# Final output stage: the last transposed tile is divided over two PSUM banks and shared between ScalarE squares and VectorE gain multiplies

A Trainium2 kernel in raw Bass, reviewed for correctness before it was run.

## The reference

~~~python
import jax, jax.numpy as jnp
from jax import lax
import numpy as np
D_MODEL = 1024
BATCH = 1
SEQ = 512
DEPTH = 1
CHUNK = 64
RWKV_HEADS = 16
RWKV_HEAD_DIM = 64
RWKV_DIM = RWKV_HEADS * RWKV_HEAD_DIM
DECAY_LORA = 64
ICL_LORA = 64
GATE_LORA = 128
RWKV_COLS = 3 * RWKV_DIM + DECAY_LORA + ICL_LORA + GATE_LORA
RWKV_SPLITS = (RWKV_DIM, 2 * RWKV_DIM, 3 * RWKV_DIM, 3 * RWKV_DIM + DECAY_LORA, 3 * RWKV_DIM + DECAY_LORA + ICL_LORA)
GN_EPS = 64e-5
ATT_HQ = 16
ATT_HKV = 4
ATT_GROUP = ATT_HQ // ATT_HKV
ATT_DH = 64
WINDOW = 128
WINDOW_CHUNKS = WINDOW // CHUNK
Q_COLS = ATT_HQ * ATT_DH
KV_COLS = ATT_HKV * ATT_DH
QKV_COLS = Q_COLS + 2 * KV_COLS
N_BRANCH = 2
GATE_COLS = N_BRANCH * D_MODEL
IN_COLS = RWKV_COLS + QKV_COLS + GATE_COLS
D_FF = 2816
CONV_WIDTH = 3
RMS_EPS = 1e-6
NEG_INF = -1e30
kernel_name = 'hybrid_rwkv7_swa_sink_convffn'
def rmsnorm(x, g):
    xf = x.astype(jnp.float32)
    y = xf * lax.rsqrt(jnp.mean(xf * xf, axis=-1, keepdims=True) + RMS_EPS)
    return (y * g.astype(jnp.float32)).astype(x.dtype)
def token_shift(z):
    return jnp.pad(z[:, :-1], ((0, 0), (1, 0), (0, 0)))
def rwkv7_time_mix(z, mu, w0, w2, a0, a2, g2, k_k, k_a, r_k, lnx_w, lnx_b):
    B, T, _ = z.shape
    f32 = jnp.float32
    z = z + (token_shift(z) - z) * mu
    r, k, v, zw, za, zg = jnp.split(z, RWKV_SPLITS, axis=-1)
    w_log = -jax.nn.softplus(-(w0 + jnp.tanh(zw) @ w2).astype(f32)) - 0.5
    decay = jnp.exp(-jnp.exp(w_log))
    a = jax.nn.sigmoid((a0 + za @ a2).astype(f32))
    g = jax.nn.sigmoid(zg) @ g2
    def heads(t):
        return t.reshape(B, T, RWKV_HEADS, RWKV_HEAD_DIM)
    kf = k.astype(f32)
    kk = heads(kf * k_k.astype(f32))
    kk = kk / jnp.maximum(jnp.sqrt(jnp.sum(kk * kk, axis=-1, keepdims=True)), 1e-12)
    k_mod = kf * (1.0 + (a - 1.0) * k_a.astype(f32))
    rh, wh, kh, vh, ah = heads(r.astype(f32)), heads(decay), heads(k_mod), heads(v.astype(f32)), heads(a)
    def tm(t):
        return jnp.swapaxes(t, 0, 1)
    def step(S, inp):
        r_t, w_t, k_t, v_t, aa_t, bb_t = inp
        sa = jnp.einsum('bhvk,bhk->bhv', S, aa_t)
        S = S * w_t[:, :, None, :] + sa[..., None] * bb_t[:, :, None, :] + v_t[..., None] * k_t[:, :, None, :]
        y_t = jnp.einsum('bhvk,bhk->bhv', S, r_t)
        return S, y_t
    S0 = jnp.zeros((B, RWKV_HEADS, RWKV_HEAD_DIM, RWKV_HEAD_DIM), f32)
    _, y = lax.scan(step, S0, (tm(rh), tm(wh), tm(kh), tm(vh), tm(-kk), tm(kk * ah)))
    y = tm(y)
    mean = jnp.mean(y, axis=-1, keepdims=True)
    var = jnp.mean(jnp.square(y - mean), axis=-1, keepdims=True)
    y = (y - mean) * lax.rsqrt(var + GN_EPS)
    y = y.reshape(B, T, RWKV_DIM) * lnx_w.astype(f32) + lnx_b.astype(f32)
    bonus = jnp.sum(rh * kh * r_k.astype(f32), axis=-1, keepdims=True) * vh
    y = (y + bonus.reshape(B, T, RWKV_DIM)) * g.astype(f32)
    return y.astype(z.dtype)
def window_sink_attention(q, k, v, sink):
    B, T, _ = q.shape
    f32 = jnp.float32
    n_chunks = T // CHUNK
    qb = q.reshape(B, n_chunks, CHUNK, ATT_HKV, ATT_GROUP, ATT_DH).astype(f32)
    kb = k.reshape(B, n_chunks, CHUNK, ATT_HKV, ATT_DH).astype(f32)
    vb = v.reshape(B, n_chunks, CHUNK, ATT_HKV, ATT_DH).astype(f32)
    pad = ((0, 0), (WINDOW_CHUNKS - 1, 0), (0, 0), (0, 0), (0, 0))
    kp = jnp.pad(kb, pad)
    vp = jnp.pad(vb, pad)
    keys = jnp.concatenate([kp[:, i:i + n_chunks] for i in range(WINDOW_CHUNKS)], axis=2)
    vals = jnp.concatenate([vp[:, i:i + n_chunks] for i in range(WINDOW_CHUNKS)], axis=2)
    key_chunk = (jnp.arange(n_chunks)[:, None] - (WINDOW_CHUNKS - 1)
                 + jnp.repeat(jnp.arange(WINDOW_CHUNKS), CHUNK)[None, :])
    valid = key_chunk >= 0
    s = jnp.einsum('bcqhgd,bckhd->bchgqk', qb, keys) * (ATT_DH ** -0.5)
    s = jnp.where(valid[None, :, None, None, None, :], s, NEG_INF)
    sink_logit = jnp.broadcast_to(sink.astype(f32).reshape(ATT_HKV, ATT_GROUP)[None, None, :, :, None, None],
                                  s.shape[:-1] + (1,))
    p = jax.nn.softmax(jnp.concatenate([s, sink_logit], axis=-1), axis=-1)[..., :-1]
    o = jnp.einsum('bchgqk,bckhd->bcqhgd', p, vals)
    return o.reshape(B, T, Q_COLS).astype(q.dtype)
def conv_ffn(h, w_up, conv_w, conv_b, w_down):
    T = h.shape[1]
    u = h @ w_up
    up = jnp.pad(u, ((0, 0), (CONV_WIDTH - 1, 0), (0, 0)))
    c = conv_b + sum(conv_w[i] * up[:, i:i + T] for i in range(CONV_WIDTH))
    gate, val = jnp.split(c, 2, axis=-1)
    return (jax.nn.silu(gate) * val) @ w_down
def setup_inputs(seed: int = 0) -> dict:
    key = jax.random.key(seed)
    ks = jax.random.split(key, 32)
    f32 = jnp.float32
    L = DEPTH
    def nrm(k, shape, scale):
        return jax.random.normal(k, shape, f32) * scale
    return {
        'x': nrm(ks[0], (BATCH, SEQ, D_MODEL), 1.0),
        'norm1_g': 1.0 + nrm(ks[1], (L, D_MODEL), 0.05),
        'w_in': nrm(ks[2], (L, D_MODEL, IN_COLS), D_MODEL ** -0.5),
        'rwkv_mu': jax.random.uniform(ks[3], (L, RWKV_COLS), f32),
        'w0': jax.random.uniform(ks[4], (L, RWKV_DIM), f32, -6.0, 0.0),
        'w2': nrm(ks[5], (L, DECAY_LORA, RWKV_DIM), 0.1),
        'a0': nrm(ks[6], (L, RWKV_DIM), 0.5),
        'a2': nrm(ks[7], (L, ICL_LORA, RWKV_DIM), ICL_LORA ** -0.5),
        'g2': nrm(ks[8], (L, GATE_LORA, RWKV_DIM), GATE_LORA ** -0.5),
        'k_k': 0.85 + nrm(ks[9], (L, RWKV_DIM), 0.05),
        'k_a': 1.0 + nrm(ks[10], (L, RWKV_DIM), 0.05),
        'r_k': nrm(ks[11], (L, RWKV_HEADS, RWKV_HEAD_DIM), 0.1),
        'lnx_w': 1.0 + nrm(ks[12], (L, RWKV_DIM), 0.05),
        'lnx_b': nrm(ks[13], (L, RWKV_DIM), 0.02),
        'b_qkv': nrm(ks[14], (L, QKV_COLS), 0.02),
        'attn_sink': nrm(ks[15], (L, ATT_HQ), 1.0),
        'gate_b': nrm(ks[16], (L, GATE_COLS), 0.1),
        'w_proj_a': nrm(ks[17], (L, RWKV_DIM, D_MODEL), RWKV_DIM ** -0.5),
        'w_proj_b': nrm(ks[18], (L, Q_COLS, D_MODEL), Q_COLS ** -0.5),
        'w_out': nrm(ks[19], (L, D_MODEL, D_MODEL), D_MODEL ** -0.5),
        'norm2_g': 1.0 + nrm(ks[20], (L, D_MODEL), 0.05),
        'w_up': nrm(ks[21], (L, D_MODEL, 2 * D_FF), D_MODEL ** -0.5),
        'conv_w': nrm(ks[22], (L, CONV_WIDTH, 2 * D_FF), CONV_WIDTH ** -0.5),
        'conv_b': nrm(ks[23], (L, 2 * D_FF), 0.02),
        'w_down': nrm(ks[24], (L, D_FF, D_MODEL), D_FF ** -0.5),
        'normf_g': 1.0 + nrm(ks[25], (D_MODEL,), 0.05),
    }
def reference(x, norm1_g, w_in, rwkv_mu, w0, w2, a0, a2, g2, k_k, k_a, r_k, lnx_w, lnx_b,
              b_qkv, attn_sink, gate_b, w_proj_a, w_proj_b, w_out, norm2_g, w_up, conv_w,
              conv_b, w_down, normf_g):
    for l in range(DEPTH):
        h = rmsnorm(x, norm1_g[l])
        z = h @ w_in[l]
        z_rwkv, z_qkv, z_gate = jnp.split(z, (RWKV_COLS, RWKV_COLS + QKV_COLS), axis=-1)
        z_qkv = z_qkv + b_qkv[l]
        q, k, v = jnp.split(z_qkv, (Q_COLS, Q_COLS + KV_COLS), axis=-1)
        gates = jax.nn.sigmoid(z_gate + gate_b[l])
        g_a, g_b = jnp.split(gates, N_BRANCH, axis=-1)
        y_a = rwkv7_time_mix(z_rwkv, rwkv_mu[l], w0[l], w2[l], a0[l], a2[l], g2[l],
                             k_k[l], k_a[l], r_k[l], lnx_w[l], lnx_b[l]) @ w_proj_a[l]
        y_b = window_sink_attention(q, k, v, attn_sink[l]) @ w_proj_b[l]
        x = x + (g_a * y_a + g_b * y_b) @ w_out[l]
        x = x + conv_ffn(rmsnorm(x, norm2_g[l]), w_up[l], conv_w[l], conv_b[l], w_down[l])
    return rmsnorm(x, normf_g)
_drawn_inputs = setup_inputs
def setup_inputs(seed=0):
    import zlib
    import numpy as np
    out = dict(_drawn_inputs(seed))
    spreads = {}
    factors = {'w2': 4.484,
     'k_k': 4.216,
     'k_a': 3.26,
     'lnx_w': 3.757,
     'lnx_b': 8.0,
     'b_qkv': 4.393,
     'attn_sink': 8.0,
     'gate_b': 4.425,
     'conv_b': 4.033}
    for name, (base, spread) in spreads.items():
        noise = np.random.default_rng([zlib.crc32(name.encode()), seed]).standard_normal(out[name].shape)
        drawn = base * np.exp(spread * noise) if base else spread * noise
        out[name] = __import__('jax').numpy.asarray(drawn.astype(out[name].dtype))
    for name, factor in factors.items():
        out[name] = (out[name] * factor).astype(out[name].dtype)
    return out
~~~

## The kernel before

This version failed with a data race:

~~~text
PsumBankConflict: PSUM bank conflict (core 0): Activation READ(ps3) and the earlier DVE READ(ps3) both use PSUM bank 3, partitions 0-31, and nothing orders them: the earlier instruction is DVE instruction #1113 and engine Activation is only synchronized with DVE instructions through #1112. Two engines may not access one 2048-byte PSUM bank within the same 32-partition quadrant at the same time, reads included and whether or not their bytes overlap (here partitions 0-127 on DVE and 0-127 on Activation): the bank is one single-ported RAM per partition and the hardware does not arbitrate. On trn2 the NEFF runs to completion and NRT reports TRAINIUM_NC_ERROR_TYPE_PSUM_COLLISION (NRT_EXEC_COMPLETED_WITH_ERR, code 1004), a colliding read can return corrupted data and a colliding Activation or DVE write is mostly dropped; measured for every pairing of a PE write, an Activation read or write and a DVE read or write in one block, clean across quadrants and across banks. Order the two with a semaphore wait, or put them on different banks. (neuron-cc's scheduler fences such pairs, in a pass concourse does not run; Tile serializes the accesses to each PSUM bank.)
Prior Instruction I-4506 : DVE TensorTensor wait:S[y_t]>=8 out=[dt.float32@yt_127_set+896:[[4096, 128], [1024, 4], [1, 128]]] in=[dt.float32@ps3_set:[[512, 128], [1, 512]], dt.float32@gf_126_set+896:[[1024, 128], [0, 4], [1, 128]]] op=AluOpType.mult  update:S[y_gained]++1
[cut]
~~~

Parts that the change does not touch are left out, as marked.

~~~python
from contextlib import ExitStack, contextmanager
import numpy as np
import concourse.bass as bass
from concourse import mybir
F32 = mybir.dt.float32
F32R = mybir.dt.float32r
F16 = mybir.dt.float16
U32 = mybir.dt.uint32
ALU = mybir.AluOpType
ACT = mybir.ActivationFunctionType
AX = mybir.AxisListType.X
P = 128
T = 512
D = 1024
KT = D // P
NT = T // P
C = 128
HD = 64
PAIRS = 8
DFF = 2816
FT = DFF // P
RW = 3328
QKV = 1536
AC = 64
LEVELS = 7
CHUNK_TILE = (3, 6, 9, 11, 13, 16, 18, 21)
HALF_EXP = float(-0.5 * np.exp(-0.5))
NEG = -1e30
RAW, HL = 4, 2
N_AUX, N_QKV, N_RKV, N_GATE, N_PROJ, N_OUT, N_UP = 0, 2, 14, 38, 54, 70, 78
N_DOWN = N_UP + 2 * FT
N_END = N_DOWN + 3 * KT
DOWN_K = (8, 8, FT - 16)
PARAMS, N_PAR = {}, 0
# ... lines 35 to 39 left out
PAR_ROWS = (126, 88, 88)
# ... lines 41 to 55 left out
def build(nc, x, norm1_g, w_in, rwkv_mu, w0, w2, a0, a2, g2, k_k, k_a, r_k, lnx_w, lnx_b,
          b_qkv, attn_sink, gate_b, w_proj_a, w_proj_b, w_out, norm2_g, w_up, conv_w,
          conv_b, w_down, normf_g, out):
    with ExitStack() as ctx:
        def sb(name, shape, dt=F32):
            return ctx.enter_context(nc.sbuf_tensor(name, shape, dt))
        def sem(name):
            return ctx.enter_context(nc.semaphore(name))
# ... lines 64 to 93 left out
        K = 1024
        def size(shape, dt):
            return (int(np.prod(shape[1:])) * (2 if dt == F16 else 4) + 31) // 32 * 32
        def at(off, name, shape, dt=F32):
            assert off + size(shape, dt) <= arena_bytes, name
# ... lines 99 to 107 left out
        XHL, ZR, QR, KVR = 0, 32 * K, 80 * K, 96 * K
        WR = KVR + 2 * 2 * (T + AC) * 4
# ... lines 110 to 129 left out
        PREP = WR + 15 * K + 128
# ... lines 131 to 182 left out
        ot = at(X1 + 16 * K, "ot", [P, 2, T])
        junk2 = at(X1 + 23 * K, "junk2", [P, NT, P])
        ysums = at(X1 + 22 * K, "ysums", [P, NT, KT])
        xnh = at(XHL, "xnh", [P, KT, T], F32R)
        xnl = at(XHL + 16 * K, "xnl", [P, KT, T], F32R)
        cg = at(X1 + 22 * K, "cg", [P, T])
        cv = at(X1 + 24 * K, "cv", [P, T])
        gf = at(X1 + 26 * K, "gf", [P, D])
        yt = at(XHL, "yt", [P, NT, D])
        gates = nc.dram_tensor("gates_scratch", (16, P, T), F32, kind="Internal").ap()
        attn = nc.dram_tensor("attn_scratch", (P, KT, T), F32, kind="Internal").ap()
        ps = [ctx.enter_context(nc.psum_tensor(f"ps{b}", [P, T], F32)) for b in range(8)]
# ... lines 195 to 278 left out
        var_ps = sem("var_ps")
        std_ready = sem("std_ready")
        vex_ready = sem("vex_ready")
        rstd_ps = sem("rstd_ps")
        bonus_ps = sem("bonus_ps")
        gmul_ps = sem("gmul_ps")
        yh_ready = sem("yh_ready")
        yl_ready = sem("yl_ready")
        mix_ready = sem("mix_ready")
        mh_ready = sem("mh_ready")
        ml_ready = sem("ml_ready")
        xblk_in = [sem(f"xblk_in{b}") for b in range(2)]
        sq1_ready = sem("sq1_ready")
        acc_ready = sem("acc_ready")
        tot_ps = sem("tot_ps")
        rms_ready = sem("rms_ready")
        rms_ps = sem("rms_ps")
        rs_ready = sem("rs_ready")
        conv_done = sem("conv_done")
        xnh_ready = sem("xnh_ready")
        xnl_ready = sem("xnl_ready")
        silu_ready = sem("silu_ready")
        h_ready = sem("h_ready")
        hh_ready = sem("hh_ready")
        hl_ready = sem("hl_ready")
        gf_in = sem("gf_in")
        y_t = sem("y_t")
        y_gained = sem("y_gained")
        ysum_ready = sem("ysum_ready")
        y_sq = sem("y_sq")
        y_rms = sem("y_rms")
        out_ready = [sem(f"out_ready{e}") for e in range(2)]
        stored = sem("stored")
        w_in_v = w_in[0].rearrange("(k p) c -> p k c", p=P)
        w_up_v = w_up[0].rearrange("(k p) c -> p k c", p=P)
        w_down_v = w_down[0].rearrange("(k p) c -> p k c", p=P)
        w_out_v = w_out[0].rearrange("(k p) c -> p k c", p=P)
        w_pa_v = w_proj_a[0].rearrange("(k p) c -> p k c", p=P)
        w_pb_v = w_proj_b[0].rearrange("(h k p) c -> h p k c", h=2, p=HD)
        w_q_v = w_in[0, :, RW:RW + D].rearrange("(k p) (h t c) -> h p k t c", p=P, h=2, c=HD)
        w_k_v = w_in[0, :, RW + D:RW + QKV].rearrange("(k p) (b h t c) -> b h p k t c", p=P, b=2,
                                                      h=2, c=HD)
        x_v = x[0].rearrange("(j p) c -> p j c", p=P)
        out_v = out[0].rearrange("(j p) c -> p j c", p=P)
        def flat(ap):
            return ap.rearrange("p a b -> p (a b)")
        def low_half(t, lv):
            return t.rearrange("p (x b c) -> p x b c", b=2, c=1 << lv)[:, :, 0, :]
        def high_half(t, lv):
            return t.rearrange("p (x b c) -> p x b c", b=2, c=1 << lv)[:, :, 1, :]
        def load_values(n, b):
            return (n - b) * 8 + 32
        block = ctx.enter_context(nc.Block())
        @block.sync
        def _(sp):
            def load(n, b, pieces, reuse=True):
                if reuse:
                    sp.wait_ge(w_lo, n - 3)
                for dst, src in pieces:
                    sp.dma_start(dst, src).then_inc(loaded[b], 16)
            def by_k(b, src, kn=KT):
# ... lines 340 to 373 left out
            with sp.Fori(0, 4) as i:
                for u in range(4):
                    b = (2 + u) % RAW
                    cols = bass.ts(i * 2 + u // 2, P)
                    if u % 2:
                        pieces = by_k(b, w_pa_v[:, :, cols])
                    else:
                        pieces = [(raw[0:HD, b], w_pb_v[0][:, :, cols]),
                                  (raw[HD:P, b], w_pb_v[1][:, :, cols])]
# ... lines 383 to 398 left out
            for j in range(NT):
                for part in range(2 if j == 0 else 1):
                    cols = slice(part * (D // 2), (part + 1) * (D // 2)) if j == 0 else slice(0, D)
                    sp.wait_ge(out_ready[j % 2], 1 if j == 1 else j + part if j else part + 1)
                    sp.dma_start(out_v[:, j, cols], yt[:, j, cols]).then_inc(stored, 16)
            sp.wait_ge(stored, 16 * (NT + 1))
        @block.gpsimd
        def _(pool):
# ... lines 407 to 435 left out
            for b in range(2):
                for u in range(4):
                    g, ii = divmod(u, 2)
                    src = sv[b][g][ii:ii + 1].to_broadcast([HD, 2])
                    pool.dma_start(sink[b * HD:(b + 1) * HD, 2 * u:2 * u + 2], src,
                                   allow_slow_non_contiguous=True).then_inc(misc_in, 16)
# ... lines 442 to 470 left out
            def attention_out(c):
                pool.wait_ge(o_done, c + 1)
                cols = slice(c * AC, (c + 1) * AC)
                pool.dma_start(attn[:, :, cols], q[:, :, cols]).then_inc(q_stored, 16)
            def gate_out(t):
# ... lines 476 to 485 left out
            def attention_back(i):
                if i < 3:
                    pool.wait_ge(pair_done, 2 * i + 2)
                else:
                    pool.wait_ge(xf_ready, 2 * PAIRS)
                dst = qb[:, 2 * i:2 * i + 2, :] if i < 3 else q67[:, :, :]
                pool.dma_start(dst, attn[:, 2 * i:2 * i + 2, :]).then_inc(q_back[i], 16)
            for c in range(6):
# ... lines 494 to 535 left out
            with pool.Fori(0, 3) as i:
                for u in range(2):
                    pool.wait_ge(slot_done, i * 2 + N_OUT + u + 1)
                    pool.dma_start(xblk[:, u], x_v[:, :, bass.ts(i * 2 + 2 + u, P)])\
                        .then_inc(xblk_in[u], 16)
            pool.dma_start(gf[:, :], normf_g.rearrange("(o n) -> o n", o=1).to_broadcast([P, D]))\
                .then_inc(gf_in, 16)
            pool.wait_ge(gf_in, 16)
        @block.scalar
        def _(act):
# ... lines 546 to 553 left out
            for name, src in (("g1", norm1_g[0]), ("gn2", norm2_g[0]), ("mu", rwkv_mu[0]),
                              ("w0", w0[0]), ("a0", a0[0]), ("kk", k_k[0]), ("bg", gate_b[0])):
                o, n = PARAMS[name]
                act.dma_start(rows[o:o + n, 0, :], src.rearrange("(n p) -> n p", p=P))\
                    .then_inc(g1_in if name == "g1" else rows_in, 16)
            act.wait_ge(consts, 1)
            table(ACT.Sqrt)
# ... lines 561 to 579 left out
            def keep(dst, n, bank, mt):
                act.wait_ge(slot_done, n + 1)
                act.activation(dst, ps[bank][:, :], ACT.Copy, scale=omu[:, mt:mt + 1] if
                               isinstance(mt, int) else omu[:, bass.ds(mt, 1)]).then_inc(half_read, 1)
            act.wait_ge(consts, 2)
            act.wait_ge(par_ready, 2)
# ... lines 586 to 646 left out
            def exponentials_of(n):
# ... lines 648 to 650 left out
                act.activation(e[:, :, 0:1], cum[:, :, C // 2 - 1:C // 2], ACT.Exp, scale=-1.0)
                act.activation(em[:, :].unsqueeze(2), cum[:, :, C // 2 - 1:C // 2], ACT.Exp)
                act.activation(ei[:, :], t0[:, :], ACT.Exp, scale=-1.0).then_inc(exps_ready, 1)
                table(ACT.Sqrt)
            def norm_square(d):
                act.wait_ge(out_ps, d + 1)
                act.activation(ysq[:, :], ps[6][:, :], ACT.Square).then_inc(ysq_ready, 1)
                act.activation(ysb[:, :], ps[6][:, :], ACT.Copy, scale=pcol("lw", d))\
                    .then_inc(y_scaled, 1)
# ... lines 660 to 799 left out
            def projections(i, first=False):
                for u in range(4):
# ... lines 802 to 808 left out
                    if u % 2:
                        act.wait_ge(mix_ready, m + 1)
                        act.activation(mh[:, bass.ds(m, 1), :], ta[:, u // 2, :].unsqueeze(1),
                                       ACT.Copy).then_inc(mh_ready, 1)
            projections(0, first=True)
            with act.Fori(1, 4) as i:
                projections(i)
            with act.Fori(0, 2) as i:
                for u in range(4):
# ... lines 818 to 821 left out
                    act.wait_ge(acc_ready, m + 1)
                    act.activation(sq1[:, 0, :], ps[u % 2][:, :], ACT.Square)\
                        .then_inc(sq1_ready, 1)
                    act.activation(xnh[:, bass.ds(m, 1), :], ps[u % 2][:, :], ACT.Copy,
# ... lines 826 to 836 left out
            with act.Fori(0, FT // 2) as i:
                for u in range(4):
                    n, j = i * 4 + N_UP + u, i * 2 + u // 2
                    split(n + 2, u % RAW, u % 2)
                    act.wait_ge(ps_free, n + 1)
                    c, half = (cg, cv)[u % 2], (u % 2) * FT
                    act.activation(c[:, :], sq1[:, u % 2, :], ACT.Identity,
                                   scale=par[:, bass.ds(j + (PARAMS["cw2"][0] + half), 1)],
                                   bias=par[:, bass.ds(j + (PARAMS["cb"][0] + half), 1)])\
                        .then_inc(half_read, 1)
                    act.wait_ge(conv_done, i * 4 + u + 1)
                    if u % 2 == 0:
                        act.activation(cg[:, :], cg[:, :], ACT.Silu).then_inc(silu_ready, 1)
                    else:
                        act.wait_ge(h_ready, j + 1)
                        act.activation(hh[:, bass.ds(j, 1), :], cv[:, :], ACT.Copy)\
                            .then_inc(hh_ready, 1)
            def squares(t):
                act.wait_ge(y_t, t + 1)
                if t:
                    act.wait_ge(y_sq, t)
                for j in range(NT):
                    ins = act.activation(junk2[:, j, :], ps[2 + t % 2][:, j * P:(j + 1) * P],
                                         ACT.Square, accum_out=ysums[:, j, t:t + 1])
                ins.then_inc(y_sq, 1)
            table(ACT.Sqrt)
            for u in range(24):
                if u < 22:
                    split(N_DOWN + u + 2, u % RAW, u % 2)
                if u % 3 == 0 and u:
                    squares(u // 3 - 1)
            squares(KT - 1)
            act.wait_ge(ysum_ready, 1)
            act.activation(stat[:, 4:8], stat[:, 0:4], ACT.Sqrt, scale=1.0 / D,
                           bias=eps_col[:, 0:1]).then_inc(y_rms, 1)
            act.wait_ge(ysum_ready, 2)
            act.wait_ge(y_gained, KT)
            for j in (1, 3):
                act.activation(yt[:, j, :], yt[:, j, :], ACT.Copy, scale=stat[:, 8 + j:9 + j])\
                    .then_inc(out_ready[1], 1)
        @block.vector
        def _(dve):
            chain = Chain(dve, dve_chain)
            def split(n, b, hb):
                dve.wait_ge(w_hi, n + 1)
                dve.tensor_tensor(flat(wlo[:, hb]), flat(raw[:, b]), flat(whi[:, hb]).bitcast(F32),
                                  ALU.subtract).then_inc(w_lo, 1)
            def lo_part(dst, src, hi, s, k):
                dve.tensor_tensor(dst, src, hi.bitcast(F32), ALU.subtract).then_inc(s, k)
            for half in range(2):
                dve.wait_ge(x_sq, half + 1)
                dve.reciprocal(stat[:, 8 + 2 * half:10 + 2 * half],
                               stat[:, 4 + 2 * half:6 + 2 * half]).then_inc(x_inv, 1)
                dve.wait_ge(x_inv, half + 1)
                for j in (2 * half, 2 * half + 1):
                    dve.tensor_scalar(xt[:, j, :], xt[:, j, :], stat[:, 8 + j:9 + j], None,
                                      ALU.mult).then_inc(x_scaled, 1)
            split(0, 0, 0)
            dve.wait_ge(g1_ready, 1)
            for k in range(KT):
                dve.wait_ge(xh_ready, k + 1)
                dve.scalar_tensor_tensor(xl[:, k, :], ps[k][:, :], col["g1"][:, k:k + 1],
                                         xh[:, k, :].bitcast(F32), ALU.mult, ALU.subtract)\
                    .then_inc(xl_ready, 1)
            split(1, 1, 1)
            dve.wait_ge(par_ready, 1)
            dve.tensor_scalar(whalf[:, :], col["w0"], 0.5, None, ALU.mult)
# ... lines 904 to 907 left out
            def shift(dst, n, bank, mt):
                dve.wait_ge(half_read, n + 1 if isinstance(n, int) and n < 2 else n - (N_RKV - 2) + 1)
                dve.scalar_tensor_tensor(dst[:, 1:T], ps[bank][:, 0:T - 1],
                                         par[:, bass.ds(mt + om, 1)], dst[:, 1:T], ALU.mult,
# ... lines 912 to 919 left out
            def maxima(c):
                mask = notfirst[:, bass.ds(c * AC, P)].unsqueeze(1).to_broadcast([P, 4, P])
                dve.wait_ge(scores_ps, 2 * c + 2)
                for half in range(2):
                    last = dve.tensor_tensor(sc[:, half:8:2, :],
                                             ps[2 + half][:, :].rearrange("p (u k) -> p u k", k=P),
                                             mask, ALU.add)
                chain(last)
                chain(dve.tensor_reduce(mx[:, :], sc[:, :, :], AX, ALU.max))
                chain(dve.tensor_tensor(mx[:, :], mx[:, :], sink[:, :], ALU.max))
# ... lines 930 to 932 left out
            def normalise(c):
# ... lines 934 to 936 left out
                dve.tensor_tensor(sc[:, :, :], sc[:, :, :],
                                  den[:, :].unsqueeze(2).to_broadcast([P, 8, P]), ALU.mult)\
                    .then_inc(probs_ready, 1)
            def pcol(name, n):
# ... lines 941 to 946 left out
            def decays(n):
# ... lines 948 to 951 left out
                dve.tensor_tensor(chunks(t0[:, :]), chunks(wcum[:, :]),
                                  chunks(wcum[:, :])[:, :, C // 2 - 1:C // 2].to_broadcast(
                                      [P, NT, C]), ALU.subtract).then_inc(rel_ready, 1)
            def prepare(n):
# ... lines 956 to 972 left out
                def a_tilde():
                    dve.wait_ge(exps_ready, n + 1)
                    dve.scalar_tensor_tensor(ar[:, 1 - par2, :, 0:C], chunks(kkn[:, :]), -1.0,
                                             e[:, :, 0:C], ALU.mult, ALU.mult)
                    dve.tensor_tensor(carry[:, par2, 1:NT].unsqueeze(2), e[:, 0:NT - 1, C:C + 1],
                                      em[:, 1:NT].unsqueeze(2), ALU.mult)
                def r_tilde():
                    dve.tensor_tensor(ar[:, 1 - par2, :, C:2 * C], chunks(r_p), e[:, :, 1:C + 1],
# ... lines 981 to 994 left out
            def spread(dst, src):
                return dve.tensor_copy(dst[:, :].rearrange("p (u v) -> p u v", v=HD),
                                       src[:, :].unsqueeze(2).to_broadcast([P, 2 * NT, HD]))
            def key_norms(n):
                dve.wait_ge(norm_ready, n + 1)
# ... lines 1000 to 1006 left out
            def masked(n, f):
# ... lines 1008 to 1012 left out
                dve.memset(carrier[:, f:f + 1], 0.0)
                dve.copy_predicated(dst, causal[:, :].bitcast(U32).unsqueeze(1)
                                    .to_broadcast([P, 2, 2 * C]),
                                    ps[f % 4][:, :].rearrange("p (j t) -> p j t", j=2))\
                    .then_inc(g_ready, 1)
            def add_bonus(d):
                dve.wait_ge(bonus_ps, d + 1)
                dst, bank = (tile(d + 8), 5) if d < PAIRS - 1 else (bp[:, :], 2)
                chain(dve.tensor_tensor(dst, tile(d + 16), ps[bank][:, :], ALU.mult))
            def scaled_output(d):
# ... lines 1023 to 1025 left out
            def with_bonus(d):
                product = tile(d + 8) if d < PAIRS - 1 else bp[:, :]
                chain(dve.scalar_tensor_tensor(ysb[:, :], ysb[:, :], pcol("lb", d), product,
                                               ALU.add, ALU.add))
# ... lines 1030 to 1033 left out
            def invert(n, d, following):
                dve.wait_ge(rk_product, n + 1)
                for lv in range(LEVELS):
                    for g in range(2):
                        dve.wait_ge(v_ps, n * (2 * LEVELS) + (2 * lv + g + 1))
                        vg = v1[:, 2 * g:2 * g + 2].rearrange("p j h t -> p (j h t)")
                        if lv == 0:
                            mask = level_mask[:, 0, :].unsqueeze(1).to_broadcast([P, 4, C])
                            dve.tensor_tensor(vg.rearrange("p (u t) -> p u t", t=C),
                                              ps[2 * g][:, :].rearrange("p (u t) -> p u t", t=C),
                                              mask, ALU.mult).then_inc(v_ready, 1)
                            continue
                        n_b, m = C >> (lv + 1), 1 << lv
                        mask = low_half(level_mask[:, lv, :], lv).unsqueeze(1)\
                            .to_broadcast([P, 4, n_b, m])
                        by_unit = [low_half(t, lv).rearrange("p (u x) c -> p u x c", u=4)
                                   for t in (vg, ps[2 * g][:, :])]
                        dve.tensor_tensor(by_unit[0], by_unit[1], mask, ALU.mult)\
                            .then_inc(v_ready, 1)
                    if lv == 0:
                        for g in range(2):
                            yg, vg = (t[:, 2 * g:2 * g + 2].rearrange("p j h t -> p (j h) t")
                                      for t in (yy, v1))
                            dve.wait_ge(v_ready, n * (2 * LEVELS) + (g + 1))
                            dve.tensor_tensor(yg, vg, ident16[:, :].unsqueeze(1).to_broadcast(
                                [P, 4, C]), ALU.add).then_inc(y_start, 1)
                    else:
                        yg = low_half(yy[:, 2:4].rearrange("p j h t -> p (j h t)"), lv)
                        dve.wait_ge(y_ps, n * (2 * LEVELS - 2) + 2 * lv)
# ... lines 1063 to 1175 left out
            def projections(i, first=False):
                for u in range(4):
# ... lines 1178 to 1181 left out
                    if u % 2 == 0:
                        dve.wait_ge(gate_ready, m + 1)
                        dve.tensor_tensor(ta[:, u // 2, :], ps[0][:, :], gs[:, u // 2, 1, :],
                                          ALU.mult).then_inc(ps_free, 1)
                    else:
                        dve.tensor_tensor(gs[:, u // 2, 0, :], ps[1][:, :], gs[:, u // 2, 0, :],
                                          ALU.mult).then_inc(ps_free, 1)
# ... lines 1189 to 1191 left out
                        dve.wait_ge(mh_ready, m + 1)
                        lo_part(ml[:, bass.ds(m, 1), :], ta[:, u // 2, :].unsqueeze(1),
                                mh[:, bass.ds(m, 1), :], ml_ready, 1)
            projections(0, first=True)
# ... lines 1196 to 1216 left out
            dve.tensor_copy(rs1[:, :].rearrange("p (j c) -> p j c", c=P),
                            stat[:, 4:8].unsqueeze(2).to_broadcast([P, NT, P]))\
                .then_inc(rms_ready, 1)
            dve.wait_ge(rs_ready, 1)
            with chain.loop(FT // 2, 4) as i:
                for u in range(4):
                    n, j = i * 4 + N_UP + u, i * 2 + u // 2
                    c, src, half = (cg, cv)[u % 2], sq1[:, u % 2, :], (u % 2) * FT
                    dve.wait_ge(slot_done, n + 1)
                    dve.tensor_tensor(src, ps[u % 2][:, :], rs1[:, :], ALU.mult)\
                        .then_inc(ps_free, 1)
                    split(n + 2, u % RAW, u % 2)
                    dve.wait_ge(half_read, n - (N_UP - 26) + 1)
                    chain(dve.scalar_tensor_tensor(
                        c[:, 1:T], sq1[:, u % 2, 0:T - 1],
                        par[:, bass.ds(j + (PARAMS["cw1"][0] + half), 1)], c[:, 1:T],
                        ALU.mult, ALU.add))
                    dve.scalar_tensor_tensor(
                        c[:, 2:T], sq1[:, u % 2, 0:T - 2],
                        par[:, bass.ds(j + (PARAMS["cw0"][0] + half), 1)], c[:, 2:T],
                        ALU.mult, ALU.add).then_inc(conv_done, 1)
                    if u % 2:
                        dve.wait_ge(conv_done, i * 4 + u + 1)
                        dve.wait_ge(silu_ready, j + 1)
                        dve.tensor_tensor(cv[:, :], cv[:, :], cg[:, :], ALU.mult)\
                            .then_inc(h_ready, 1)
                        dve.wait_ge(hh_ready, j + 1)
                        dve.tensor_tensor(hl[:, bass.ds(j, 1), :], cv[:, :],
                                          hh[:, bass.ds(j, 1), :].bitcast(F32),
                                          ALU.subtract).then_inc(hl_ready, 1)
            dve.wait_ge(gf_in, 16)
            def gained(t):
                if t < KT - 1:
                    dve.wait_ge(y_sq, t + 1)
                else:
                    dve.wait_ge(y_t, t + 1)
                cols = slice(t * P, (t + 1) * P)
                dve.tensor_tensor(yt[:, :, cols],
                                  ps[2 + t % 2][:, :].rearrange("p (j c) -> p j c", c=P),
                                  gf[:, cols].unsqueeze(1).to_broadcast([P, NT, P]),
                                  ALU.mult).then_inc(y_gained, 1)
            for u in range(24):
                n = N_DOWN + u
                if u < 22 and u != 11:
                    split(n + 2, u % RAW, u % 2)
                if u % 3 == 0 and u:
                    gained(u // 3 - 1)
                if u % 3 == 2:
                    m = u // 3
                    dve.wait_ge(slot_done, n + 1)
                    dve.tensor_tensor(ot[:, m % 2, :], x1[:, m, :], ps[m % 2][:, :], ALU.add)\
                        .then_inc(ps_free, 1)
                if u == 11:
                    split(n + 2, u % RAW, u % 2)
            gained(KT - 1)
            dve.wait_ge(y_sq, KT)
            dve.tensor_reduce(stat[:, 0:4], ysums[:, :, :], AX, ALU.add).then_inc(ysum_ready, 1)
            dve.wait_ge(y_rms, 1)
            dve.reciprocal(stat[:, 8:12], stat[:, 4:8]).then_inc(ysum_ready, 1)
            dve.wait_ge(ysum_ready, 2)
            dve.wait_ge(y_gained, KT)
            for j, cols in ((0, slice(0, D // 2)), (0, slice(D // 2, D)), (2, slice(0, D))):
                dve.tensor_scalar(yt[:, j, cols], yt[:, j, cols], stat[:, 8 + j:9 + j], None,
                                  ALU.mult).then_inc(out_ready[0], 1)
        @block.tensor
        def _(pe):
            class Tile:
                def __init__(self, n, bank, hi, lo, free):
                    self.n, self.bank, self.hi, self.lo, self.free, self.k = n, bank, hi, lo, free, 0
                def __call__(self, count):
                    n, hb, o = self.n, self.n % HL, ps[self.bank][:, :]
                    for _ in range(count):
                        k = self.k
                        if k == 0:
                            pe.wait_ge(w_lo, n + 1)
                            pe.wait_ge(ps_free, self.free)
                        pe.matmul(o, whi[:, hb, k, :], self.hi(k), start=k == 0, stop=False)
                        pe.matmul(o, whi[:, hb, k, :], self.lo(k), start=False, stop=False)
                        ins = pe.matmul(o, wlo[:, hb, k, :], self.hi(k), start=False,
                                        stop=k == KT - 1)
                        if k == KT - 1:
                            ins.then_inc(slot_done, 1)
                        self.k = k + 1
            def product(n, hb, bank, hi, lo, kn=KT, first=True, last=True, tile_n=None,
                        before_last=None, ready=None):
                pe.wait_ge(w_lo, n + 1)
                if first and tile_n is not None:
                    pe.wait_ge(ps_free, tile_n - 1)
                for k in range(kn):
                    if ready:
                        ready(k)
# ... lines 1308 to 1312 left out
                    ins = pe.matmul(ps[bank][:, :], wlo[:, hb, k, :], hi(k), start=False,
                                    stop=last and k == kn - 1)
                ins.then_inc(slot_done, 1)
            pe.wait_ge(consts, 1)
# ... lines 1317 to 1341 left out
            def attention_scores(c):
                pe.wait_ge(win_in, c + 1)
                for t in range(0, 8, 2):
                    for half in range(2):
                        hs = slice(half * HD, (half + 1) * HD)
                        ins = pe.matmul(ps[2 + half][:, t // 2 * P:(t // 2 + 1) * P],
                                        qc[hs, t:t + 2, :].rearrange("p a b -> p (a b)"),
# ... lines 1349 to 1359 left out
            def small_products(n, banks=(4, 5)):
                cols = slice(n * P, (n + 1) * P)
                for h in range(2):
                    hs = slice(h * HD, (h + 1) * HD)
                    pe.matmul(ps[banks[h]][:, :], lora[hs, cols], lora_in[hs, :], start=True,
                              stop=True).then_inc(lora_ps, 1)
# ... lines 1366 to 1395 left out
            def scores(n, d, fill):
# ... lines 1397 to 1399 left out
                for f in range(0, 8, 2):
# ... lines 1401 to 1407 left out
                    for j in range(j0, j0 + 2):
                        for h in range(2):
                            hs = slice(h * HD, (h + 1) * HD)
                            ins = pe.matmul(ps[(f + h) % 4][:, (j - j0) * 2 * C:(j - j0 + 1) * 2 * C],
                                            src[hs, j * C:(j + 1) * C], ar[hs, 1 - n % 2, j, :],
# ... lines 1413 to 1428 left out
            def invert(n, d, following, fill):
                def y_written(g, lv):
                    if lv == 1:
                        pe.wait_ge(y_start, n * 2 + g + 1)
                    else:
                        pe.wait_ge(y_ready[g], n * (LEVELS - 1) + (lv - 1))
                def transposed(g, lv):
# ... lines 1436 to 1443 left out
                for lv in range(LEVELS):
# ... lines 1445 to 1452 left out
                    for g in range(2):
                        if lv == 0:
                            if g == 0:
                                pe.wait_ge(tok_ready, n * 2 + 1)
                            else:
                                pe.wait_ge(vp_ready, n + 1)
                        else:
                            y_written(g, lv)
                        for u in range(4):
                            j, h = 2 * g + u // 2, u % 2
                            o = ps[2 * g][:, u * C:(u + 1) * C]
                            if lv:
                                ins = pe.matmul(low_half(o, lv), n1[:, j, h, :],
                                                low_half(yy[:, j, h, :], lv), start=True,
                                                stop=True)
                            else:
                                ins = pe.matmul(o, n1[:, j, h, :], ident16[:, :], start=True,
                                                stop=True)
# ... lines 1471 to 1551 left out
            FILL = {"tokens": 1, (0, "masks"): 3, (1, "masks"): 1, (1, "update"): 1, (2, "masks"): 1,
                    (2, "update"): 1, (5, "update"): 1, (6, "masks"): 1, (6, "update"): 1,
                    "remainder": 1, "inverse": 1, (2, "state"): 1, (3, "state"): 1, "scores": 1}
            FILL_FIRST = {**FILL, "tokens": 1, (0, "masks"): 2, (1, "masks"): 0, (1, "update"): 0,
                          (2, "masks"): 0, (2, "update"): 0, "scores": 1}
            FILL_LAST = {**FILL, (5, "masks"): 1, (5, "update"): 2, (6, "masks"): 2, (6, "update"): 1,
                         "remainder": 1, "inverse": 1}
            class Filler:
# ... lines 1560 to 1562 left out
                def following(self):
                    self.t += 1
                    free = N_GATE + self.t if self.t else N_GATE - 2
                    self.tile = Tile(N_GATE + self.t, 7, xs(xh), xs(xl), free)
                def __call__(self, count):
                    for _ in range(count):
                        if self.tile.k == KT:
                            self.following()
                        self.tile(1)
# ... lines 1572 to 1616 left out
            for n in range(1, PAIRS):
                table = FILL if n < PAIRS - 1 else FILL_LAST
                pe.wait_ge(xf_ready, n * 2)
                pe.wait_ge(kqn_ready, n + 1)
# ... lines 1621 to 1653 left out
            with pe.Fori(0, 2) as i:
                for u in range(4):
# ... lines 1656 to 1659 left out
                            pe.matmul(ps[u % 2][:, j * P:(j + 1) * P], xblk[:, u % 2, j, :],
                                      ident[:, :], start=False, stop=False)
                    product(n, u % 2, u % 2, xs(mh), xs(ml), tile_n=n, before_last=residual,
                            ready=(lambda k: pe.wait_ge(ml_ready, k + 1)) if u == 0 else None)
            first = Tile(N_UP, 0, xs(xnh), xs(xnl), N_UP - 1)
            for k in range(KT):
                if k == 4:
                    pe.wait_ge(acc_ready, 9)
                    for j in range(NT):
                        ins = pe.matmul(ps[2][:, j:j + 1], rs1[:, j * P:(j + 1) * P], ones[:, 0:1],
                                        start=True, stop=True)
                    ins.then_inc(tot_ps, 1)
                pe.wait_ge(xnl_ready, k + 1)
                first(1)
            pe.wait_ge(rms_ready, 2)
            for j in range(NT):
                ins = pe.transpose(ps[3][:, j * P:(j + 1) * P], rs1[:, j * P:(j + 1) * P],
                                   ident[:, :])
            ins.then_inc(rms_ps, 1)
            def up_tile(i, u):
                n = i * 4 + N_UP + u
                product(n, u % 2, u % 2, xs(xnh), xs(xnl), tile_n=n)
            for u in range(1, 4):
                up_tile(0, u)
            with pe.Fori(1, FT // 2) as i:
                for u in range(4):
                    up_tile(i, u)
            def turn_output(t):
                pe.wait_ge(ps_free, t + (N_DOWN + 1))
                for j in range(NT):
                    ins = pe.transpose(ps[2 + t % 2][:, j * P:(j + 1) * P],
                                       ot[:, t % 2, j * P:(j + 1) * P], ident[:, :])
                ins.then_inc(y_t, 1)
            def down(u):
                n, (m, s) = N_DOWN + u, divmod(u, 3)
                product(n, u % 2, m % 2, lambda k: hh[:, 8 * s + k, :],
                        lambda k: hl[:, 8 * s + k, :], kn=DOWN_K[s], first=s == 0, last=s == 2,
                        tile_n=N_DOWN + m,
                        ready=(lambda k: pe.wait_ge(hl_ready, 8 * s + k + 1)) if m == 0 else None)
            for u in range(24):
                down(u)
                if u % 3 == 0 and u:
                    turn_output(u // 3 - 1)
            turn_output(KT - 1)
_INS = ["x", "norm1_g", "w_in", "rwkv_mu", "w0", "w2", "a0", "a2", "g2", "k_k", "k_a", "r_k",
        "lnx_w", "lnx_b", "b_qkv", "attn_sink", "gate_b", "w_proj_a", "w_proj_b", "w_out",
        "norm2_g", "w_up", "conv_w", "conv_b", "w_down", "normf_g"]
def kernel(**inputs):
    import concourse.bacc as bacc
    from concourse.bass_utils import run_bass_kernel_spmd
    nc = bacc.Bacc("TRN2", target_bir_lowering=False, num_devices=1)
    arrays, args = {}, []
    for name in _INS:
        a = np.ascontiguousarray(inputs[name])
        arrays[f"in_{name}"] = a
        args.append(nc.dram_tensor(f"in_{name}", a.shape, mybir.dt.from_np(a.dtype),
                                   kind="ExternalInput").ap())
    args.append(nc.dram_tensor("out", (1, T, D), F32, kind="ExternalOutput").ap())
    build(nc, *args)
    return run_bass_kernel_spmd(nc, [arrays], core_ids=[0]).results[0]["out"]
~~~

## The change

The last output tile is transposed half into `ps[3]` and half into `ps[4]`. ScalarE's sum-of-squares pass and VectorE's gain multiply can then work on it together without sharing a bank. ScalarE starts on bank 3 and VectorE on bank 4; they swap halves through `y_sq_half` and `y_gained`. Earlier tiles keep the order of squares first and gain second, and the final waits on `y_gained` rise to `KT + 1` for the extra increment.

~~~diff
--- before.py
+++ after.py
@@ -305,8 +305,9 @@
         y_t = sem("y_t")
         y_gained = sem("y_gained")
         ysum_ready = sem("ysum_ready")
         y_sq = sem("y_sq")
+        y_sq_half = sem("y_sq_half")
         y_rms = sem("y_rms")
         out_ready = [sem(f"out_ready{e}") for e in range(2)]
         stored = sem("stored")
         w_in_v = w_in[0].rearrange("(k p) c -> p k c", p=P)
@@ -864,14 +865,24 @@
                 if u < 22:
                     split(N_DOWN + u + 2, u % RAW, u % 2)
                 if u % 3 == 0 and u:
                     squares(u // 3 - 1)
-            squares(KT - 1)
+            act.wait_ge(y_t, KT)
+            act.wait_ge(y_sq, KT - 1)
+            for j in range(NT):
+                if j == NT // 2:
+                    act.wait_ge(y_gained, KT)
+                ins = act.activation(junk2[:, j, :],
+                                     ps[3 + j // 2][:, (j % 2) * P:(j % 2 + 1) * P], ACT.Square,
+                                     accum_out=ysums[:, j, KT - 1:KT])
+                if j == NT // 2 - 1:
+                    ins.then_inc(y_sq_half, 1)
+            ins.then_inc(y_sq, 1)
             act.wait_ge(ysum_ready, 1)
             act.activation(stat[:, 4:8], stat[:, 0:4], ACT.Sqrt, scale=1.0 / D,
                            bias=eps_col[:, 0:1]).then_inc(y_rms, 1)
             act.wait_ge(ysum_ready, 2)
-            act.wait_ge(y_gained, KT)
+            act.wait_ge(y_gained, KT + 1)
             for j in (1, 3):
                 act.activation(yt[:, j, :], yt[:, j, :], ACT.Copy, scale=stat[:, 8 + j:9 + j])\
                     .then_inc(out_ready[1], 1)
         @block.vector
@@ -1245,12 +1256,9 @@
                                           hh[:, bass.ds(j, 1), :].bitcast(F32),
                                           ALU.subtract).then_inc(hl_ready, 1)
             dve.wait_ge(gf_in, 16)
             def gained(t):
-                if t < KT - 1:
-                    dve.wait_ge(y_sq, t + 1)
-                else:
-                    dve.wait_ge(y_t, t + 1)
+                dve.wait_ge(y_sq, t + 1)
                 cols = slice(t * P, (t + 1) * P)
                 dve.tensor_tensor(yt[:, :, cols],
                                   ps[2 + t % 2][:, :].rearrange("p (j c) -> p j c", c=P),
                                   gf[:, cols].unsqueeze(1).to_broadcast([P, NT, P]),
@@ -1267,15 +1275,23 @@
                     dve.tensor_tensor(ot[:, m % 2, :], x1[:, m, :], ps[m % 2][:, :], ALU.add)\
                         .then_inc(ps_free, 1)
                 if u == 11:
                     split(n + 2, u % RAW, u % 2)
-            gained(KT - 1)
+            last = slice((KT - 1) * P, KT * P)
+            dve.wait_ge(y_t, KT)
+            for b in (1, 0):
+                if b == 0:
+                    dve.wait_ge(y_sq_half, 1)
+                dve.tensor_tensor(yt[:, 2 * b:2 * b + 2, last],
+                                  ps[3 + b][:, 0:2 * P].rearrange("p (j c) -> p j c", c=P),
+                                  gf[:, last].unsqueeze(1).to_broadcast([P, 2, P]),
+                                  ALU.mult).then_inc(y_gained, 1)
             dve.wait_ge(y_sq, KT)
             dve.tensor_reduce(stat[:, 0:4], ysums[:, :, :], AX, ALU.add).then_inc(ysum_ready, 1)
             dve.wait_ge(y_rms, 1)
             dve.reciprocal(stat[:, 8:12], stat[:, 4:8]).then_inc(ysum_ready, 1)
             dve.wait_ge(ysum_ready, 2)
-            dve.wait_ge(y_gained, KT)
+            dve.wait_ge(y_gained, KT + 1)
             for j, cols in ((0, slice(0, D // 2)), (0, slice(D // 2, D)), (2, slice(0, D))):
                 dve.tensor_scalar(yt[:, j, cols], yt[:, j, cols], stat[:, 8 + j:9 + j], None,
                                   ALU.mult).then_inc(out_ready[0], 1)
         @block.tensor
@@ -1686,9 +1702,13 @@
                     up_tile(i, u)
             def turn_output(t):
                 pe.wait_ge(ps_free, t + (N_DOWN + 1))
                 for j in range(NT):
-                    ins = pe.transpose(ps[2 + t % 2][:, j * P:(j + 1) * P],
+                    if t < KT - 1:
+                        dst = ps[2 + t % 2][:, j * P:(j + 1) * P]
+                    else:
+                        dst = ps[3 + j // 2][:, (j % 2) * P:(j % 2 + 1) * P]
+                    ins = pe.transpose(dst,
                                        ot[:, t % 2, j * P:(j + 1) * P], ident[:, :])
                 ins.then_inc(y_t, 1)
             def down(u):
                 n, (m, s) = N_DOWN + u, divmod(u, 3)
~~~

## The check

The check is the build for the chip, then a run in the instruction-level simulator with its race detector on. The run must end, and the outputs must be finite and agree with the reference within bounds. The ways it can end:

A. it passes
B. a data race: two accesses to the same memory (SBUF, PSUM or DRAM) that nothing orders, a PSUM bank conflict among them
C. a semaphore race: a wait that different increments can meet, or an increment or clear that is not ordered with a wait and can change what the wait sees
D. deadlock or hang: instructions wait on each other for ever, whether the build finds the cycle, the simulator stops, or the run times out
E. NaN or inf turns up in an output or on the way
F. wrong values: finite, but they differ from the reference by more than the check allows
G. a read of memory that was never written or still holds another tile's data, or an access out of bounds
H. the build refuses the kernel: no space, an operand or instruction that the hardware rules do not allow, or a check of the builder such as low-precision accumulation
I. the chip stops the program with an error

## The review, before the run

**Banks 3 and 4, last tile.** PE writes j=0,1 to `ps[3]` and j=2,3 to `ps[4]`, columns 0-255 of each, then increments `y_t` to 8. Both readers wait for `y_t` 8.
- ScalarE reads bank 3 and raises `y_sq_half` at j=1. VectorE's b=0 read of bank 3 waits for that.
- VectorE's b=1 read of bank 4 is the 8th `y_gained` increment (seven from `gained(0..6)`). ScalarE's j=2 waits for `y_gained` at KT=8.
- Neither wait depends on the other in a circle, so the old conflict is closed and the handshake cannot deadlock.

**Reuse of banks 3 and 4 by PE.** `turn_output(7)` waits for `ps_free` 130, raised by VectorE at u=23. By then VectorE has run `gained(5)` on bank 3, which waited for `y_sq` 6 and so covers `squares(5)`. The small products used bank 4 much earlier, and the split chain `w_hi` to `w_lo` orders ScalarE and VectorE ahead of PE. Safe.

**Shapes.** Output `yt[:, 2*b:2*b+2, last]`, input `[P, 2, 128]` and the broadcast `gf` agree. j maps to bank 3+j//2 and column block j%2 on both sides.

**Counts.**
- `y_sq` reaches 8, and the reduce waits for 8.
- The repeated writes of `junk2` keep their wait, `y_sq` at KT-1.
- `y_gained` reaches 9, and both final waits ask for KT+1=9.
- `y_sq_half` is one more semaphore. The total cannot be counted from the visible lines, but the limit is probably not reached.

**Output stores: the place that deserves the least trust.** The SP queue waits with `sp.wait_ge(out_ready[j % 2], 1 if j == 1 else j + part if j else part + 1)`. The increments are these:
- VectorE raises `out_ready[0]` three times: j=0 first half (1), j=0 second half (2), j=2 (3).
- ScalarE raises `out_ready[1]` twice: j=1 (1), j=3 (2).

Values waited for:
- j=0: 1 and 2. Correct.
- j=1: 1. Correct.
- j=2: `j + part` = 2 on `out_ready[0]`. Value 2 only covers the second half of j=0. The multiply on `yt[:, 2, :]` gives value 3, so the store of `yt[:, 2, :]` is unordered with VectorE's in-place write of the same bytes.
- j=3: 3 on `out_ready[1]`, which never passes 2. This wait can never be met.

The two values are effectively exchanged: j=2 needs 3 and j=3 needs 2. No other visible line increments either semaphore.

The change does not touch this code. The earlier version stopped at the bank conflict in the last tile, before the stores ran. Its build also got past the unsatisfiable wait, so a build-time refusal is unlikely now.

**Which fault shows first.** SP issues the j=2 store before it reaches the j=3 wait. At that store SP is ordered with VectorE only through the second `tensor_scalar`. A detector that follows ordering rather than luck in timing reports the `yt` read against the third `tensor_scalar`, whichever runs first. If it credited SP with a semaphore value already at 3, the run would instead hang at the j=3 wait. ScalarE's first row takes about 1 µs (1024 elements at 0.83 ns plus a fixed cost), and VectorE's three multiplies take a similar time, so timing alone gives no safe order.

**Numerics.** Arithmetic is unchanged: the same squares and sums, and the same gain.

Chances: A 2%, B 78%, C 2%, D 15%, E 0.5%, F 1%, G 0.5%, H 1%, I 0%.

Forecast: B

## The result

The version failed with a data race.

~~~text
RaceCondition: Single-core race (core 0)
READ(yt_127) without proper synchronization with prior op WRITE(yt_127) which is DVE instruction #1119, but this READ is only synchronized with DVE instructions through #1118. The current op is SDMA packets on HWDGE queue of SP (qSPDynamicHW) engines 0,1,2,3,4,5,6,7,8,9,10,11,12,13,14,15 (#305 on engine 0).
Prior Instruction I-4518 : DVE TensorScalarPtr out=[dt.float32@yt_127_set+2048:[[4096, 128], [1, 1024]]] in=[dt.float32@yt_127_set+2048:[[4096, 128], [1, 1024]], dt.float32@stat_set+10:[[16, 128], [1, 1]]] op0=AluOpType.mult reverse0=False op1=AluOpType.bypass reverse1=False apply_transpose=False is_tensor_scalar_addr=False is_scalar_tensor_tensor=False is_tensor_tensor_scan=False negate_second_output=False  update:S[out_ready0]++1
Current Instruction I-682 :  SP DMACopy wait:S[out_ready0]>=2 out=[dt.float32@out_set+262144:[[1024, 128], [1, 1024]]] in=[dt.float32@yt_127_set+2048:[[4096, 128], [1, 1024]]] queue=qSPDynamicHW mode=Copy oob_is_err=True cce_op=AluOpType.bypass single_packet=False ant_dge_precooked=True  update:S[stored]+=16
~~~

## The repair

A later version passed the same check. Against the failing version:

~~~diff
--- before.py
+++ after.py
@@ -391,23 +391,24 @@
                     b = (2 + u) % RAW
                     src = w_up_v[:, :, (u % 2) * DFF:][:, :, bass.ts(i * 2 + u // 2, P)]
                     load(i * 4 + N_UP + u, b, by_k(b, src))
             with sp.Fori(0, 2) as i:
                 for u in range(12):
                     b = (2 + u) % RAW
                     m, s = divmod(u, 3)
                     src = w_down_v[:, 8 * s:8 * s + DOWN_K[s], bass.ts(i * 4 + m, P)]
                     load(i * 12 + N_DOWN + u, b, by_k(b, src, DOWN_K[s]))
-            for j in range(NT):
-                for part in range(2 if j == 0 else 1):
-                    cols = slice(part * (D // 2), (part + 1) * (D // 2)) if j == 0 else slice(0, D)
-                    sp.wait_ge(out_ready[j % 2], 1 if j == 1 else j + part if j else part + 1)
-                    sp.dma_start(out_v[:, j, cols], yt[:, j, cols]).then_inc(stored, 16)
+            h = D // 2
+            for j, cols, e, count in ((0, slice(0, h), 0, 1), (0, slice(h, D), 0, 2),
+                                      (1, slice(0, D), 1, 1), (2, slice(0, D), 0, 3),
+                                      (3, slice(0, D), 1, 2)):
+                sp.wait_ge(out_ready[e], count)
+                sp.dma_start(out_v[:, j, cols], yt[:, j, cols]).then_inc(stored, 16)
             sp.wait_ge(stored, 16 * (NT + 1))
         @block.gpsimd
         def _(pool):
             chain = Chain(pool, pool_chain)
             def diagonal(t, value):
                 chain(pool.memset(t[:, :], 0.0))
                 chain(pool.affine_select(out=t[:, :], in_=t[:, :], compare_op=ALU.not_equal,
                                          fill=value, base=0, pattern=[[-1, P]],
                                          channel_multiplier=1))
~~~

## Why

The fault is in the SP queue's store loop, which the change did not touch:

`sp.wait_ge(out_ready[j % 2], 1 if j == 1 else j + part if j else part + 1)`

VectorE raises `out_ready[0]` three times, in the order of its loop `for j, cols in ((0, slice(0, D // 2)), (0, slice(D // 2, D)), (2, slice(0, D)))`. The first half of row block 0 gives 1, the second half gives 2, and row block 2 gives 3. ScalarE raises `out_ready[1]` twice, through `for j in (1, 3)`: row block 1 gives 1 and row block 3 gives 2.

The waited-for value in each store is as follows.

| store | wait in the code | value that covers it |
|---|---|---|
| j=0, part 0 | `out_ready[0]` >= 1 | 1 |
| j=0, part 1 | `out_ready[0]` >= 2 | 2 |
| j=1 | `out_ready[1]` >= 1 | 1 |
| j=2 | `out_ready[0]` >= 2 | 3 |
| j=3 | `out_ready[1]` >= 3 | 2 |

The j=2 store asks only for the value that the second half of row block 0 has already supplied, so it adds no ordering. The message shows exactly this. The current instruction is `SP DMACopy wait:S[out_ready0]>=2`, reading `yt_127_set+2048`, which is row block 2 because each row block has 1024 elements. The prior write is the DVE `TensorScalarPtr` on the same 1024 elements, with its scalar at `stat_set+10`, which is `stat[:, 8 + j:9 + j]` for j=2. It is instruction #1119, and the store is ordered only through #1118. By loop order #1118 is the second half of row block 0.

The j=3 wait is a second fault in the same expression. `out_ready[1]` receives only two increments in the lines shown, so a wait for 3 cannot be met. SP issues the j=2 store before it reaches that wait, and the race stopped the run first. That SP would then have hung is an inference from the counts and was not run.

The earlier version carried the same store loop. Its run stopped at the bank-3 conflict, so the loop's fault did not come out. The changed handshake on banks 3 and 4 has no part in this failure: the two racing instructions are the row-block-2 multiply, issued by VectorE after that handshake, and SP's store of that block.

The repair replaces the nested conditional by a list of `(j, cols, e, count)`. The entry `(2, slice(0, D), 0, 3)` makes the store wait for the third increment, which is attached to the multiply that writes the block. That is the real ordering and does not merely quiet the detector. The entry `(3, slice(0, D), 1, 2)` lowers the impossible wait to the last value ScalarE produces, which removes the latent hang. The other three entries repeat the old counts and `h = D // 2` only names a width. The stores and their total, five times 16 against `16 * (NT + 1)`, are unchanged. The later version passed the check.

The evidence does not settle what values the unordered store would have read, since the detector judges ordering and stopped the run.

## On a chip

Yes, by the code: the DMA may read row block 2 before or while VectorE scales it, so unnormalised values could reach `out`. Whatever that store read, by the lines shown SP would then wait for ever on `out_ready[1]` reaching 3, the unsatisfiable semaphore wait that the Trainium skill's page "Debugging Trainium Hangs" lists as a cause of hangs. Neither was run on a chip.

## The review in hindsight

The review was right, and the message agrees with it down to the semaphore value and the row block. The deciding step was to list the increments of `out_ready[0]` and `out_ready[1]` in issue order and set each store's waited-for number beside them. That gave "`j + part` = 2 on `out_ready[0]`" against the needed 3, although the line lay outside the diff.

It also placed the two faults in code order. The j=2 store comes before the j=3 wait, so a detector that goes by ordering speaks before the hang does. Its remark that the earlier version's build had got past the impossible wait sensibly lowered the chance of a refusal at build time.

The new bank handshake was closed with counts first, so it did not draw the forecast towards a fresh PSUM conflict. There is no real flaw to name.

## What to carry to other kernels

When a run stopped at one fault, check the code that runs after that point, changed or not, because the earlier failure can hide it. For a semaphore that a single compute engine raises, write down the increments in issue order with their running value, and set every consumer's threshold against the increment that covers its bytes; DMAs in flight together on one semaphore cannot be counted this way, because their increments mix. A threshold below that increment leaves the bytes unordered unless something else orders them, and a threshold above the last value the semaphore reaches can never be met. A threshold computed from a loop index deserves this most when one producer splits an item into two increments.
